# A change to a kernel

A Trainium2 kernel in raw Bass. Each change is traced through the code before it is run; then its result is given, and at the end why.

## The inputs

From the reference program:

~~~python
D_MODEL = 1024
BATCH = 1
SEQ = 512
DEPTH = 1
DEC_BATCH = 1
DEC_SEQ = 64
PAST_LEN = 512
CHUNK = 64
SSM_WIDTH = D_MODEL
SSM_GROUP = 16
SSM_GROUPS = SSM_WIDTH // SSM_GROUP
SSM_STATE = 64
N_HEADS = 16
HEAD_DIM = 64
N_KV_HEADS = 4
Q_PER_KV = N_HEADS // N_KV_HEADS
ATT_WIDTH = N_HEADS * HEAD_DIM
KV_WIDTH = N_KV_HEADS * HEAD_DIM
WINDOW = 128
WIN_CHUNKS = WINDOW // CHUNK
N_MEM = 256
X_HEADS = 4
X_HEAD_DIM = D_MODEL // X_HEADS
X_WIDTH = X_HEADS * X_HEAD_DIM
D_FF = 4 * D_MODEL
EPS = 1e-6
NEG_INF = -1e30
OFF_Q = SSM_WIDTH
OFF_K = OFF_Q + ATT_WIDTH
OFF_V = OFF_K + KV_WIDTH
OFF_GS = OFF_V + KV_WIDTH
OFF_GA = OFF_GS + D_MODEL
IN_WIDTH = OFF_GA + D_MODEL
kernel_name = "hybrid_s5_swa_streaming_step"
~~~

The reference program's inputs, by name, type and shape:

~~~text
x_prompt: float32 [1, 512, 1024]
x_sample: float32 [1, 64, 1024]
mem_prompt: float32 [1, 256, 1024]
cache_win_k: float32 [1, 1, 128, 4, 64]
cache_win_v: float32 [1, 1, 128, 4, 64]
state_ssm_re: float32 [1, 1, 64, 64]
state_ssm_im: float32 [1, 1, 64, 64]
cache_mem_k: float32 [1, 1, 256, 4, 256]
cache_mem_v: float32 [1, 1, 256, 4, 256]
norm_mix_pre: float32 [1, 1024]
norm_mix_post: float32 [1, 1024]
w_in: float32 [1, 1024, 4608]
ssm_a_re: float32 [1, 64, 64]
ssm_a_im: float32 [1, 64, 64]
ssm_log_dt: float32 [1, 64]
ssm_b_re: float32 [1, 64, 64, 16]
ssm_b_im: float32 [1, 64, 64, 16]
ssm_c_re: float32 [1, 64, 16, 64]
ssm_c_im: float32 [1, 64, 16, 64]
ssm_d: float32 [1, 1024]
w_glu: float32 [1, 1024, 1024]
attn_sinks: float32 [1, 16]
p_ssm: float32 [1, 1024, 1024]
p_att: float32 [1, 1024, 1024]
w_out: float32 [1, 1024, 1024]
norm_x_pre: float32 [1, 1024]
norm_x_post: float32 [1, 1024]
norm_mem: float32 [1, 1024]
w_xq: float32 [1, 1024, 1024]
w_xk: float32 [1, 1024, 1024]
w_xv: float32 [1, 1024, 1024]
w_xo: float32 [1, 1024, 1024]
norm_ff_pre: float32 [1, 1024]
norm_ff_post: float32 [1, 1024]
w_ff1: float32 [1, 1024, 4096]
w_ff2: float32 [1, 4096, 1024]
~~~

## The kernel

This version passes the check below. Parts that the changes do not touch are left out, as marked.

~~~python
import math
from contextlib import ExitStack
import concourse.bass as bass
from concourse import mybir
F32 = mybir.dt.float32
F32R = mybir.dt.float32r
I32 = mybir.dt.int32
ACT = mybir.ActivationFunctionType
ALU = mybir.AluOpType
AX = mybir.AxisListType
P = 128
D = 1024
KT = D // P
TP, TS = 512, 64
TT = TP + TS
# ... lines 16 to 21 left out
PAIRS = 32
# ... lines 23 to 30 left out
C3 = TWO_PI - C1 - C2
T_Z, T_PATT, T_GLU, T_PSSM, T_WOUT = 0, 36, 44, 52, 60
T_XK, T_XV, T_XQ, T_XO, T_FF = 68, 76, 84, 92, 100
# ... lines 34 to 39 stand in the diff
            "ssm_d")
class Chain:
    def __init__(self, eng, sem):
        self.eng, self.sem, self.base, self.k, self.i, self.per = eng, sem, 0, 0, None, 0
# ... lines 44 to 54 left out
def build(nc, a):
    ds = bass.ds
    ctx = ExitStack()
    with ctx:
        def at(off, name, shape, dt=F32):
            with ExitStack() as s:
                if off:
                    s.enter_context(nc.sbuf_tensor(f"below_{name}", [P, off // 4], F32))
                return s.enter_context(nc.sbuf_tensor(name, shape, dt))
# ... lines 64 to 77 left out
        fin = at(2528, "fin", [P, 2, PAIRS, 2])
        init = at(3040, "init", [P, 2, PAIRS])
        a4init = at(3296, "a4init", [P, 2, PAIRS])
# ... lines 81 to 104 left out
        Q0 = Z0 + 8 * TT * 4
        q4 = at(Q0, "q4", [P, 4, TT // CH, 2 * CH])
        K0 = Z0 + 16 * TT * 4
        xin = at(Q0, "xin", [P, 5, D])
        xn = at(Z0, "xn", [P, 2, D])
        xsq = [at(X0 + i * 4096, f"xsq{i}", [P, D]) for i in range(4)] + [at(N0, "xsq4", [P, D])]
        craw = at(Q0 + 20480, "craw", [P, 2, 8, HD])
        st5 = at(Q0 + 24576, "st5", [PAIRS, 5, P])
        vecs = at(Q0 + 27136, "vecs", [64, P])
# ... lines 114 to 121 left out
        btab = nxt("btab", [P, 2, 16, PAIRS])
        ctab = nxt("ctab", [P, 2, PAIRS, 16])
        pw = nxt("pw", [P, 2, 5, PAIRS])
# ... lines 125 to 128 left out
        dz = at(off[0], "dz", [P, 32, PAIRS])
# ... lines 130 to 136 left out
        braw = at(off[0], "braw", [PAIRS, 2, P, 16])
# ... lines 138 to 151 left out
        fb = at(N0 + 4 * TT * 4, "fb", [P, 2, SB, PAIRS])
        npwi = at(N0 + 4 * TT * 4 + 1024, "npwi", [P, 5, PAIRS])
        thl = at(N0 + 4 * TT * 4 + 1664, "thl", [P, 3, PAIRS])
# ... lines 155 to 172 left out
        fout = nxt("fout", [PAIRS, 4, P])
# ... lines 174 to 177 left out
        m1 = at(Q0, "m1", [P, KT, TT])
# ... lines 179 to 209 left out
        xT = at(Q0, "xT", [P, 4, D])
# ... lines 211 to 214 left out
        fL = at(A0 + KT * (TT + TS) * 4, "fL", [P, KT, TP], F32R)
        g1 = at(N0, "g1", [P, D])
        g2 = at(N0 + 4096, "g2", [P, D])
# ... lines 218 to 224 stand in the diff
        stmp = at(Z0 + 34816 + 4608, "stmp", [P, 4, HT])
        p_1 = at(N0 + 9216, "p_1", [P, HT])
        p_16 = at(N0 + 10368, "p_16", [P, HT])
# ... lines 228 to 234 left out
        sp_ = ctx.enter_context(nc.psum_tensor("sp", [P, 4, 512], F32))
# ... lines 236 to 253 left out
        def sem(name):
            return ctx.enter_context(nc.semaphore(name))
# ... lines 256 to 262 left out
        w_loaded = [sem(f"w_loaded{s}") for s in range(5)]
# ... lines 264 to 274 left out
        wl_done = sem("wl_done")
        gemm_done = sem("gemm_done")
        evac_act = sem("evac_act")
        evac_dve = sem("evac_dve")
        in_h = sem("in_h")
        in_l = sem("in_l")
# ... lines 281 to 287 stand in the diff
        xh_done = sem("xh_done")
        xl_done = sem("xl_done")
        g_ps = sem("g_ps")
        g_cp = sem("g_cp")
        st_ps = sem("st_ps")
# ... lines 293 to 299 stand in the diff
        xtab_cp = sem("xtab_cp")
        toep_cp = sem("toep_cp")
        u_stored = sem("u_stored")
# ... lines 303 to 305 left out
        y_loaded = sem("y_loaded")
        xm_cp = sem("xm_cp")
# ... lines 308 to 314 stand in the diff
        h_ready = sem("h_ready")
        y_ps = sem("y_ps")
# ... lines 317 to 374 left out
        xnr_ready = sem("xnr_ready")
# ... lines 376 to 378 left out
        th_ready = sem("th_ready")
        yh_ready = sem("yh_ready")
# ... lines 381 to 387 stand in the diff
        kept = sem("kept")
        joined = sem("joined")
# ... lines 390 to 418 left out
        ROW_BANKS = ({0: sp_[:, 0:2], 1: sp_[:, 0:2], "h": sp_[:, 2:4], 2: sp_[:, 0:2], 3: sp_[:, 2:4]},
# ... lines 420 to 422 left out
        def raw_slot(t):
            if t >= T_FF + 16 and (t - T_FF) % 16 < 8:
# ... lines 425 to 435 stand in the diff
            return n + 16 * seven_done(n)
# ... lines 437 to 447 stand in the diff
            return {"RA": (0, 0, 8), "T1": (2, 0, 4), "T3": (2, 4, 8), "T2": (1, 0, 4), "RB1": (3, 0, 4),
                    "T4": (3 if p % 2 else 1, 4, 8)}[name]
        def operand_source(p, name):
            if name == "RA":
# ... lines 452 to 462 stand in the diff
            return out22_done, 4 * (q - 1) + p + 1
        def out_done(g, c, u):
# ... lines 465 to 467 left out
            n = order.index(u)
# ... lines 469 to 488 left out
        ACT_BEFORE = {T_Z: 0, T_PATT: 36, T_GLU: 36, T_PSSM: 44, T_XK: 44, T_XQ: 52}
        DVE_BEFORE = {T_Z: 0, T_PATT: 0, T_GLU: 8, T_PSSM: 8, T_WOUT: 16, T_XK: 16, T_XQ: 16, T_XO: 24, T_FF: 24}
        block = ctx.enter_context(nc.Block())
        @block.sync
        def _(sp):
            def load_w(t, s, src):
                if not isinstance(t, int):
                    sp.wait_ge(wl_done, t - 1)
                elif t >= 2:
                    assert s == raw_slot(t)
                    sp.wait_ge(wl_done, slot_free(t))
                sp.dma_start(wraw[s][:], src).then_inc(w_loaded[s], 16)
            for i, (t0, n) in enumerate(tok):
                src = a["x_prompt"][0, t0:t0 + n, :] if i < 4 else a["x_sample"][0]
                sp.dma_start(xin[0:n, i, :], src).then_inc(x_loaded[i], 16)
# ... lines 504 to 508 left out
            for i, name in enumerate(("ssm_a_re", "ssm_a_im", None, "state_ssm_re", "state_ssm_im")):
                if name:
                    src = a[name][0] if len(a[name].shape) == 3 else a[name][0, 0]
                    sp.dma_start(st5[:, i, :], src.rearrange("(r g) p -> r (g p)", g=2)).then_inc(st5_loaded, 16)
            sp.dma_start(dz[0:PAIRS, 31, 0:2], a["ssm_log_dt"][0].rearrange("(r g) -> r g", g=2)).then_inc(st5_loaded, 16)
# ... lines 514 to 520 left out
            with nc.allow_non_contiguous_dma(reason="16 sinks, once"):
                for j in range(2):
                    for par in range(2):
                        src = a["attn_sinks"][0].rearrange("(r j p) -> j p r", j=2, p=2)[j, par]
                        sp.dma_start(sink[64 * j:64 * j + 64, par::2], src.partition_broadcast(64)).then_inc(sink_loaded, 16)
# ... lines 526 to 540 left out
                            sp.dma_start(z[r:r + 16, m, :].rearrange("k (s c) -> k s c", s=SB),
                                         y_away[m, 64 * jj:64 * jj + 64, (2 * b + g) * NB:(2 * b + g + 1) * NB]
                                         .rearrange("(s k) c -> k s c", k=16)).then_inc(y_loaded, 16)
# ... lines 544 to 550 stand in the diff
                if t >= 19 and (t - 16) % 3 == 0:
                    m = (t - 16) // 3
                    sp.wait_ge(y_ps, m)
# ... lines 554 to 556 left out
            for t0, name in ((T_PATT, "p_att"), (T_GLU, "w_glu"), (T_PSSM, "p_ssm"), (T_WOUT, "w_out"), (T_XK, "w_xk"),
                             (T_XV, "w_xv"), (T_XQ, "w_xq"), (T_XO, "w_xo")):
                for j in range(8):
                    if t0 in (T_WOUT, T_XK, T_XV, T_XO):
                        c, i, w = j // 4, j % 4, raw_slot(t0 + j)
                        if t0 + j == T_XK + 4:
                            sp.wait_ge(gemm_done, T_XK)
                        else:
                            sp.wait_ge(wl_done, slot_free(t0 + j))
                        sp.dma_start(wraw[w][:].rearrange("p (k a) c -> p k (a c)", k=2),
                                     w_of[name][:, 2 * i:2 * i + 2, 512 * c:512 * c + 512]).then_inc(w_loaded[w], 16)
# ... lines 568 to 622 left out
                    if t0 == T_XQ and j == 5:
                        sp.wait_ge(xnr_ready, 5)
                        sp.dma_start(smv[:], a["cache_mem_v"][0, 0].rearrange("(m p) h d -> p m (h d)", p=P)).then_inc(smv_loaded, 16)
            for q in range(QUARTERS):
                for j in range(8):
                    t = T_FF + 16 * q + j
                    src = w_of["w_ff1"][:, :, 1024 * q + j * P:1024 * q + (j + 1) * P]
                    if q == 0:
                        load_w(t, j % 2, src)
# ... lines 632 to 648 stand in the diff
                for j in range(8):
# ... lines 650 to 657 stand in the diff
                        sp.wait_ge(wl_done, operand_at(q, 3, "T4"))
                        sp.dma_start(xT[:], x2_away[:]).then_inc(x2_back, 16)
                    sp.dma_start(wraw[j % 2][:].rearrange("p (k a) c -> p k (a c)", k=2),
                                 w_ff2[:, 8 * q + 2 * i:8 * q + 2 * i + 2, 512 * c:512 * c + 512]).then_inc(w_loaded[j % 2], 16)
# ... lines 662 to 671 left out
        @block.gpsimd
        def _(pool):
# ... lines 674 to 690 left out
            def bk(ap, shape):
                return ap.unsqueeze(len(ap.shape)).broadcast_to(shape)
            def phase_args(m):
                sh = [P, PB, NB]
                th = bk(thl[:, 0, ds(PB * m, PB)], sh)
                tl = bk(thl[:, 1, ds(PB * m, PB)], sh)
                ci = cidx[:].unsqueeze(1).broadcast_to(sh)
# ... lines 698 to 704 left out
                g.tensor_tensor(e0, e0, e1, ALU.add).then_inc(earg_ready, 1)
            def in_table(m):
# ... lines 707 to 709 left out
                for c, (f0, f1, op) in enumerate(((0, 1, ALU.subtract), (1, 0, ALU.add))):
                    for i, (f, b) in enumerate(((f0, 0), (f1, 1))):
                        fa = fb[:, f, :, ds(PB * m, PB)].rearrange("p s j -> p j s").unsqueeze(3).broadcast_to(sh)
                        ba = btab[:, b, :, ds(PB * m, PB)].rearrange("p k j -> p j k").unsqueeze(2).broadcast_to(sh)
# ... lines 714 to 718 left out
            def out_table(m):
# ... lines 720 to 724 left out
                for c, (f0, f1, op) in enumerate(sets):
                    for i, (f, b) in enumerate((f0, f1)):
                        fa = f[:, :, ds(PB * m, PB)].rearrange("p s j -> p j s").unsqueeze(3).broadcast_to(sh)
                        ca = ctab[:, b, ds(PB * m, PB), :].unsqueeze(2).broadcast_to(sh)
# ... lines 729 to 735 left out
            def e_table(m):
                if m >= 2:
                    pool.wait_ge(h_ready, m - 1)
                pool.wait_ge(trig_ready, m + 1)
                e0 = earg[:, 0].rearrange("p (j c) -> p j c", j=PB)
# ... lines 741 to 751 stand in the diff
                    phase_args(m)
                out_table(m)
                e_table(m)
# ... lines 755 to 770 left out
                pool.wait_ge(kx_ready, half + 3)
            for n in range(9):
                pool.wait_ge(rden_ready, n + 1)
# ... lines 774 to 806 stand in the diff
                else:
                    pool.wait_ge(ff2_evac, 37 + u)
                g.tensor_tensor(o_tile(u, c), o_tile(u, 0) if c == 0 else s_tile(u), gff[:, 512 * c:512 * c + 512], ALU.mult) \
# ... lines 810 to 818 left out
        @block.scalar
        def _(act):
            seq = Chain(act, act_seq)
            s_ = nc.scalar
            def split_h(t, j):
                if isinstance(t, int):
                    w = raw_slot(t)
                    act.wait_ge(w_loaded[w], 16 * raw_uses(t))
                else:
                    w = j % 2
                    act.wait_ge(w_loaded[w], 8 * (t - w) + 16)
                if not isinstance(t, int):
                    act.wait_ge(gemm_done, t - 3)
                elif t >= T_FF + 16 and 8 <= (t - T_FF) % 16 < 11:
                    act.wait_ge(gemm_done, product_at((t - T_FF) // 16, 3, ("RA1", "T2", "T3")[(t - T_FF) % 16 - 8]))
                elif t >= 4 and t != T_FF + 2:
# ... lines 835 to 870 left out
            def cut_h(dst, src):
                n_raw[0] += 1
                act.wait_ge(raw_ready, n_raw[0])
                s_.activation(dst, src, ACT.Copy).then_inc(in_h, 1)
            def evac_z(t, j):
# ... lines 876 to 881 left out
                elif t < 2:
# ... lines 883 to 886 left out
                elif t < 8:
                    s_.activation(z[:, t, :].rearrange("p (s h c) -> p h c s", s=SB, h=2),
                                  result(j).rearrange("p h (c s) -> p h c s", s=SB), ACT.Copy).then_inc(evac_act, 1)
# ... lines 890 to 896 stand in the diff
                seq(last)
                last = s_.activation(turns[:], turns[:], ACT.Identity, bias=magic[:, 1:2])
                if m < 2:
                    last.then_inc(turns_ready, 1)
            def products(m):
                act.wait_ge(e_ready, m)
                for i in range(2):
                    for j in range(PB):
                        last = s_.activation(earg[:, i, j * NB:(j + 1) * NB], cidx[:], ACT.Copy,
                                             scale=thl[:, i, PB * m + j:PB * m + j + 1])
                last.then_inc(turns_ready, 1)
            def trig(m):
                act.wait_ge(earg_ready, m + 1)
                if m >= 2:
                    act.wait_ge(h_ready, m - 1)
                for j in range(PB):
                    s_.activation(rho[m % 2][:, j, :], cmask[:], ACT.Copy, scale=thl[:, 2, PB * m + j:PB * m + j + 1])
# ... lines 914 to 917 left out
            for t in range(8):
                split_h(t + AHEAD, t + AHEAD)
                if t == 0:
                    evac_z(0, 0)
                    act.wait_ge(st_ps, 1)
                    s_.activation(dz[:, 0:5, :], sp_[:, 3, 0:160].rearrange("p (i r) -> p i r", i=5), ACT.Copy).then_inc(st_cp, 1)
# ... lines 924 to 926 left out
                if t == 1:
                    act.wait_ge(st_ps, 2)
                    for c in range(2):
                        for q in range(2):
                            src = sp_[0:64, 2 * c + q, :].rearrange("p (r g k) -> p g r k", g=2, k=16)
                            for h in range(2):
                                last = s_.activation(ctab[64 * h:64 * h + 64, c, 16 * q:16 * q + 16, :], src[:, h], ACT.Copy)
                    last.then_inc(st_cp, 1)
                    act.wait_ge(st_cp, 2)
                    s_.activation(dz[:, 5], dz[:, 2], ACT.Exp).then_inc(disc_a, 1)
# ... lines 937 to 943 stand in the diff
                    s_.activation(dz[:, 12], dz[:, 9], ACT.Sin, scale=-0.5, bias=halfpi[:, 0:1]).then_inc(disc_a, 1)
                if t >= 2:
                    evac_z(t, t)
# ... lines 947 to 1056 left out
            s_.activation(fout[:], sp_[0:PAIRS, :, KV + P:512], ACT.Copy).then_inc(va_cp, 1)
# ... lines 1058 to 1148 left out
            def square_out(g, c, u, n):
                act.wait_ge(*out_done(g, c, u))
                src = out_tile(g, c, u)
                done, i = ((ss0_ready, 0), (ss1_ready, 1))[c]
                s_.activation(ndump[g][0:src.shape[0], 0:512], src, ACT.Square, accum_out=stat(i, u)).then_inc(done, 1)
# ... lines 1154 to 1204 left out
            for j in range(16):
# ... lines 1206 to 1208 left out
                if j in (6, 7, 12, 13):
                    key_copy((6, 7, 12, 13).index(j))
# ... lines 1211 to 1213 left out
                if j in (1, 4, 9, 10, 14):
                    n = (1, 4, 9, 10, 14).index(j)
# ... lines 1216 to 1323 left out
                  .then_inc(root5_ready, 1)
            def operand_h(q, p, name):
                if name in ("RA", "RB1"):
# ... lines 1327 to 1333 stand in the diff
                    act.wait_ge(gemm_done, g_count(T_FF + 16 * q))
                elif p:
                    act.wait_ge(gemm_done, product_at(q, p - 1, "RA1" if name == "RA" else name))
                else:
                    act.wait_ge(gemm_done, g_count(T_FF + 16 * q - {"RA": 3, "T2": 2, "T4": 2, "T1": 1, "T3": 1, "RB1": 0}[name]))
                i, k0, k1 = operand_place(p, name)
                s_.activation(wH[i][:, k0:k1, :], operand_source(p, name), ACT.Copy).then_inc(wh_done, 1)
            def keep(q, p, name):
                product, dst, bank, use = {"p1": ("RA0", p_1, 0, "12"), "p16": ("T2", p_16, 0, "11"),
                                           "p5": ("T1", p_5, 2, "21")}[name]
                act.wait_ge(gemm_done, product_at(q, p, product))
                if 4 * q + p > 4:
                    act.wait_ge(joined, join_at(q, p, use)[1] - 3)
                s_.activation(dst[:], PAIR_BANK[p % 2][bank], ACT.Copy).then_inc(kept, 1)
            def out_22(q, p):
                act.wait_ge(gemm_done, product_at(q, p, "T4"))
                s_.activation(raw[:, 0, HT:TT], PAIR_BANK[p % 2][0], ACT.Relu).then_inc(out22_done, 1)
# ... lines 1351 to 1364 left out
            def sum_h(i):
# ... lines 1366 to 1368 left out
                src = (sq, raw, stmp, raw)[i - 1]
                dst = bH[:, 0:4, HT:TT] if i == 1 else sumH[(0, 1, 0, 2)[i - 1]][:]
                s_.activation(dst, four(src), ACT.Copy).then_inc(sumh_done, 1)
            for q in range(QUARTERS):
# ... lines 1373 to 1379 stand in the diff
                    if p:
# ... lines 1381 to 1398 stand in the diff
                    pair_square(q, 3, 1)
                    pair_square(q, 3, 0)
# ... lines 1401 to 1409 left out
                for j in range(8):
                    t = T_FF + 8 + 16 * q + j
# ... lines 1412 to 1418 stand in the diff
                            sum_h(i)
            for u in range(4):
# ... lines 1421 to 1428 left out
        @block.vector
        def _(dve):
            seq = Chain(dve, dve_seq)
            v = nc.vector
            def split_l(t, j):
                w = raw_slot(t) if isinstance(t, int) else j % 2
                dve.wait_ge(wh_done, w_count(t + 1) if isinstance(t, int) else t + 1)
                high, low = halves_of(t, j)
                v.tensor_tensor(low[:], wraw[w][:], high[:], ALU.subtract).then_inc(wl_done, 1)
# ... lines 1438 to 1442 left out
            def cut_l(dst, src, h):
                n_in[0] += 1
                dve.wait_ge(in_h, n_in[0])
                v.tensor_tensor(dst, src, h, ALU.subtract).then_inc(in_l, 1)
# ... lines 1447 to 1483 left out
            row_l(3)
            row_l(4)
# ... lines 1486 to 1492 stand in the diff
            def tt(out, x0, x1, op):
                seq(v.tensor_tensor(out, x0, x1, op))
            for t in range(8):
                split_l(t + AHEAD, t + AHEAD)
                if t == 1:
# ... lines 1498 to 1507 left out
                    v.scalar_tensor_tensor(d(9), d(8), -1.0, d(8), ALU.mult, ALU.max).then_inc(disc_v, 1)
# ... lines 1509 to 1512 left out
                if t == 2:
                    tt_ = v.tensor_scalar(d(17), d(8), 4.0 / TWO_PI, None, ALU.mult)
                    seq(tt_)
                    seq(v.tensor_scalar(d(18), d(17), MAGIC, MAGIC, ALU.add, ALU.subtract))
# ... lines 1517 to 1523 stand in the diff
                    seq(v.tensor_scalar(d(19), d(19), -2.0, 1.0, ALU.mult, ALU.add))
                    tt(d(20), d(11), d(12), ALU.mult)
# ... lines 1526 to 1537 left out
                if t == 4:
# ... lines 1539 to 1555 left out
                    seq(v.tensor_copy(init[:], dz[:, 3:5, :]))
                    tt(d(21), pw[:, 0, 4, :], init[:, 0], ALU.mult)
                    tt(d(22), pw[:, 1, 4, :], init[:, 1], ALU.mult)
                    tt(a4init[:, 0], d(21), d(22), ALU.subtract)
                    tt(d(21), pw[:, 0, 4, :], init[:, 1], ALU.mult)
                    tt(d(22), pw[:, 1, 4, :], init[:, 0], ALU.mult)
                    dve.wait_ge(const_ready, 1)
                    dve.wait_ge(g_cp, 1)
# ... lines 1564 to 1570 stand in the diff
                return ap[:, ds(PB * m, PB)].unsqueeze(2)
            def turn_in(m):
                dve.wait_ge(v_ps, m + 1)
# ... lines 1574 to 1584 left out
                for i, c in ((0, 0), (2, 1)):
                    w = rot[:, i, :, NBP:NBP + 1]
                    last = v.tensor_tensor(w, w, b4(a4init[:, c], m), ALU.add)
                seq(last)
            def scan_and_turn(m):
# ... lines 1590 to 1606 left out
                start = init[:, :, PB * m:PB * m + PB].unsqueeze(3)
# ... lines 1608 to 1615 left out
            def ssm_step(m):
# ... lines 1617 to 1620 left out
                if m == 7:
                    seq(v.tensor_tensor(bias[:], dist[:].unsqueeze(1).broadcast_to([P, 8, 192]),
                                        slope[:].unsqueeze(2).broadcast_to([P, 8, 192]), ALU.mult))
# ... lines 1624 to 1666 left out
            def band_step(n, b):
# ... lines 1668 to 1676 left out
                elif n < 7:
# ... lines 1678 to 1741 left out
            def out_gain(g, c, u):
                if c == 0:
                    dve.wait_ge(ss0_ready, 5 * g + (5 if u == "h" else u + 1))
                else:
                    dve.wait_ge(ss1_ready, 5 * g + ROWS.index(u) + 1)
                src = out_tile(g, c, u)
                v.tensor_tensor(o_row(g, u)[:, 512 * c:512 * c + 512], src, (g1, g3)[g][0:src.shape[0], 512 * c:512 * c + 512], ALU.mult) \
# ... lines 1749 to 1762 left out
            def row_xn(g, u, n):
# ... lines 1764 to 1766 left out
                v.scalar_tensor_tensor(o_row(g, u), x_row(u), stat(7, u), (g2, g4)[g][0:rows], ALU.mult, ALU.mult) \
                 .then_inc(xnr_ready, 1)
# ... lines 1769 to 1801 left out
            for j in range(16):
# ... lines 1803 to 1809 left out
                if j in (2, 5, 10, 11, 14):
                    n = (2, 5, 10, 11, 14).index(j)
# ... lines 1812 to 1836 left out
            def head_norm(h):
                dve.wait_ge(xp_ready, h + 1)
                seq(v.reciprocal(rden[:, h % 2, 0:4], den[:, h % 2, 0:4]))
                v.tensor_tensor(pch[:], pch[:], rden[:, h % 2, 0:4].unsqueeze(2).broadcast_to([P, 4, NMEM]), ALU.mult).then_inc(xn_ready, 1)
            def sample_norm():
                dve.wait_ge(xp_ready, 5)
                seq(v.reciprocal(rden[:, 0, 4:6], den[:, 0, 4:6]))
                v.tensor_tensor(pcs[:], pcs[:], rden[:, 0, 4:6].unsqueeze(2).broadcast_to([P, 2, NMEM]), ALU.mult).then_inc(xn_ready, 1)
# ... lines 1845 to 1949 left out
            def operand_l(q, p, name):
                dve.wait_ge(wh_done, operand_at(q, p, name))
                i, k0, k1 = operand_place(p, name)
                v.tensor_tensor(wL[i][:, k0:k1, :], operand_source(p, name), wH[i][:, k0:k1, :], ALU.subtract).then_inc(wl_done, 1)
# ... lines 1954 to 1958 left out
            def out_12(q, p):
                dve.wait_ge(*kept_at(q, p, "p1"))
                dve.wait_ge(gemm_done, product_at(q, p, "RA1"))
                dve.wait_ge(raw_ready, N_RAW + 8 * q + 2 * p)
                v.tensor_tensor(raw[:, 0, 0:HT], PAIR_BANK[p % 2][1], p_1[:], ALU.add).then_inc(joined, 1)
            def out_21(q, p):
                dve.wait_ge(*kept_at(q, p, "p5"))
                dve.wait_ge(gemm_done, product_at(q, p, "T3"))
                v.tensor_tensor(raw[:, 1, HT:TT], p_5[:], PAIR_BANK[p % 2][0], ALU.subtract).then_inc(joined, 1)
            def out_11(q, p):
                dve.wait_ge(*kept_at(q, p, "p16"))
                dve.wait_ge(gemm_done, product_at(q, p, "RB1"))
                v.tensor_tensor(raw[:, 1, 0:HT], PAIR_BANK[p % 2][2], p_16[:], ALU.subtract).then_inc(joined, 1)
# ... lines 1972 to 2003 left out
                    v.tensor_tensor(sumL[2][:], s3r, sumH[2][:], ALU.subtract).then_inc(suml_done, 1)
            for q in range(QUARTERS):
# ... lines 2006 to 2024 stand in the diff
                        operand_l(q, p + 1, "T3")
                    else:
                        split_l(T_FF + 16 * q + 10, 2)
# ... lines 2028 to 2034 stand in the diff
                for j in range(0 if q else 8):
                    t = T_FF + 16 * q + j
# ... lines 2037 to 2048 left out
                    v.tensor_tensor(fL[:, j, :], sq[:, j % 2, 0:TP], fH[:, j, 0:TP], ALU.subtract).then_inc(in_l, 1)
                for j in range(8):
                    t = T_FF + 8 + 16 * q + j
# ... lines 2052 to 2058 stand in the diff
                    if j == 3 or (j == 7 and q < QUARTERS - 1):
                        for n in range(5):
                            evac_unit(q, j // 4, n)
# ... lines 2062 to 2069 left out
        @block.tensor
        def _(pe):
            mm = nc.tensor.matmul
            tr = nc.tensor.transpose
            def gemm(t, j, xh, xl, free, ready=None, cols=((0, HT), (HT, HT)), middle=None, later=None):
                pe.wait_ge(wl_done, t + 1)
                if free is not None:
                    pe.wait_ge(*free)
# ... lines 2078 to 2103 left out
                    last = mm(gp[:, 2 + t, 0:320], w[:, k, :], y[:, k, 256:TT], start=(n == 0), stop=(n == 3 * KT - 1))
                last.then_inc(gemm_done, 1)
            def turn_vectors():
# ... lines 2107 to 2113 stand in the diff
            def turn_rows(i):
                t0, n = tok[i]
                pe.wait_ge(xnt_ready, i + 1)
# ... lines 2117 to 2133 left out
            first_half(0, (wl_done, 1), wL[0], aH)
# ... lines 2135 to 2139 left out
            first_half(1, (wl_done, 2), wL[1], aH)
# ... lines 2141 to 2146 left out
            def z_slab(t, j, ready=None, middle=None, later=None):
                free = (evac_act, 2 if t == 2 else t - 1)
                gemm(t, j, aH, aL, free, ready, ((0, 256), (256, 320)) if isinstance(t, int) and 8 <= t < 16 else ((0, HT), (HT, HT)), middle, later)
            for t in range(8):
# ... lines 2151 to 2160 left out
                if t == 2:
                    pe.wait_ge(b_loaded, 32)
                    pe.wait_ge(st_cp, 2)
                    for c in range(2):
                        for k in range(16):
                            last = tr(sp_[:, c, k * PAIRS:(k + 1) * PAIRS], braw[:, c, :, k], ident[0:PAIRS, 0:PAIRS])
# ... lines 2167 to 2299 left out
            def last_turns():
# ... lines 2301 to 2308 left out
                for w in range(2):
                    for c in range(2):
                        tr(sp_[0:PAIRS, 2 * w + c, KV + P:512], fin[:, c, :, w], ident[:])
# ... lines 2312 to 2334 left out
            def patt_half(j, h, part=slice(0, 2)):
# ... lines 2336 to 2338 left out
                pe.wait_ge(wl_done, t + 1)
# ... lines 2340 to 2352 left out
            def band_step(n, b, wide, v_wide, v_narrow, scores, meanwhile=None):
# ... lines 2354 to 2377 left out
                for piece in (("wide",) if wide else ()) + ("narrow",):
# ... lines 2379 to 2382 left out
                    for kv in range(4):
                        c = slice(kv * HD, (kv + 1) * HD)
                        for par in range(2):
                            dst = sp_[64 * par:64 * par + 64, 2, kv * P:(kv + 1) * P]
                            st = dict(start=(kv == 0 and (piece == "wide" or not wide)),
# ... lines 2388 to 2415 left out
            for j in range(8):
                free = (evac_dve, 8 + j - 1) if j < 2 else (evac_act, ACT_BEFORE[T_GLU] + j - 1)
                gemm(T_GLU + j, j, bH, bL, free, IN_Y if j == 0 else None)
            for j in range(8):
                free = (evac_act, ACT_BEFORE[T_PSSM] + j - 1) if j < 2 else (evac_dve, 8 + j - 1)
                gemm(T_PSSM + j, j, aH, aL, free, IN_Y2 if j == 0 else None)
# ... lines 2422 to 2438 left out
            def turn_row(g, u, n):
                pe.wait_ge(xnr_ready, 5 * g + n)
# ... lines 2441 to 2447 left out
                bank = ROW_BANKS[g][u]
                for k in range(KT):
                    last = tr(bank[:, k // 4, (k % 4) * P:(k % 4) * P + rows], o_row(g, u)[:, k * P:(k + 1) * P], ident[0:rows, 0:rows])
                last.then_inc(rows_ps, 1)
            for i in range(4):
                pe.wait_ge(wl_done, T_WOUT + i + 1)
# ... lines 2454 to 2466 left out
            for i in range(2):
                pe.wait_ge(wl_done, T_WOUT + 4 + i + 1)
# ... lines 2469 to 2475 left out
            pe.wait_ge(wl_done, T_WOUT + 8)
# ... lines 2477 to 2493 left out
            for j in range(16):
                n, i = j // 4, j % 4
                pe.wait_ge(wl_done, T_XK + j + 1)
# ... lines 2497 to 2510 left out
                if j in (5, 6, 11, 12):
                    key_turn((5, 6, 11, 12).index(j))
                if j in (0, 4, 8, 9, 13):
                    r = (0, 4, 8, 9, 13).index(j)
# ... lines 2515 to 2546 left out
            def head_turn(h):
# ... lines 2548 to 2550 left out
                elif h < 3:
# ... lines 2552 to 2589 left out
            for j in range(8):
                free = (evac_act, ACT_BEFORE[T_XQ] + 2 * (j - 1)) if j < 2 else (evac_dve, DVE_BEFORE[T_XQ] + j - 1)
                gemm(T_XQ + j, j, aH, aL, free)
# ... lines 2593 to 2610 left out
            for i in range(4):
                pe.wait_ge(wl_done, T_XO + i + 1)
# ... lines 2613 to 2620 left out
            for i in range(2):
                pe.wait_ge(wl_done, T_XO + 4 + i + 1)
# ... lines 2623 to 2631 left out
            pe.wait_ge(wl_done, T_XO + 8)
# ... lines 2633 to 2654 left out
            for j in range(4):
                pe.wait_ge(wl_done, T_FF + j + 1)
# ... lines 2657 to 2684 left out
            def begin(j):
                pe.wait_ge(wl_done, T_FF + j + 1)
# ... lines 2687 to 2690 left out
            def pair_products(q, p):
                lower = slice(0, HT)
                upper = slice(HT, TT)
# ... lines 2694 to 2700 stand in the diff
                    if name == "T2":
                        pe.wait_ge(*kept_at(q, p, "p1"))
                    if name == "T3":
                        pe.wait_ge(*kept_at(q, p, "p16"))
                    if name == "RB1":
                        pe.wait_ge(*kept_at(q, p, "p5"))
                    if name == "T4":
                        pe.wait_ge(*join_at(q, p, "21"))
                    i, k0, _ = operand_place(p, operand)
                    k0 += 4 * (name == "RA1")
                    (yH, yL), kk, c = left[name]
                    for k in range(4):
                        for w, y in ((wH[i], yH), (wH[i], yL), (wL[i], yH)):
                            last = mm(bank[name], w[:, k0 + k, :], y[:, kk + k, c],
                                      start=(name in ("RA0", "RA1", "T1") and k == 0 and w is wH[i] and y is yH),
# ... lines 2716 to 2731 left out
            def ff2(q, c):
# ... lines 2733 to 2745 left out
                for i in range(1 if (q, c) == (3, 1) else 4):
                    t = T_FF + 16 * q + 8 + 4 * c + i
                    s = (4 * c + i) % 4
                    pe.wait_ge(wl_done, w_count(t + 1))
# ... lines 2750 to 2759 left out
            def last_units():
                for n, u in enumerate(UNITS):
                    for i in range(1, 4):
                        if n == 0:
                            pe.wait_ge(wl_done, w_count(T_FF + 16 * 3 + 12 + i + 1))
# ... lines 2765 to 2770 left out
            for q in range(QUARTERS):
# ... lines 2772 to 2800 left out
~~~

## The check

Each version is built for the chip and then run in the instruction-level simulator with its race detector on. The run must end, and the outputs must be finite and agree with the reference within bounds. A version can fail by a data race, a semaphore race, a deadlock, NaN or inf, wrong values, a read of memory that it has not written, or a refusal by the build. The simulator fills memory that was never written with NaN and refuses most reads of bytes that still belong to an earlier tile. The race detector takes semaphore waits and drains, with what follows from them, as order. Queue order serves between TensorE's matmuls and transposes, except in the row-tile case below; on another engine it does not order a compute instruction's write after an earlier compute instruction's read, whatever the distance. It also counts as data races, when nothing orders them, two engines on one PSUM bank and 32-partition quadrant, reads included; two matmuls from different row tiles of one tiling mode into one bank and quadrant; and two Pool instructions in which different Q7 cores both read or both write the same 16 partitions, the cores being counted from each operand's start partition. A wait on an engine's compute instruction covers its earlier compute instructions. Most reads of SBUF or PSUM bytes last written under another tensor's name are refused, padding included.

## Change 1, to the kernel above

~~~diff
--- before.py
+++ after.py
@@ -34,6 +34,7 @@
 QUARTERS = 4
 T_END = T_FF + 16 * QUARTERS
 AHEAD = 3
+STEP_READY, PHASE_READY, TURNS_READY, FACTORS_READY = 1, 2, 3, 4
 SSM_SLABS = {m: list(range(12 + 3 * m, 15 + 3 * m)) for m in range(8)}
 G_MIX_PRE, G_MIX_POST, G_X_PRE, G_X_POST, G_MEM, G_FF_PRE, G_FF_POST, G_D = range(8)
 VEC_ROWS = ("norm_mix_pre", "norm_mix_post", "norm_x_pre", "norm_x_post", "norm_mem", "norm_ff_pre", "norm_ff_post",
@@ -218,7 +219,7 @@
         g3 = at(X0, "g3", [P, D])
         g4 = at(X0 + 4096, "g4", [P, D])
         gff = at(S0 + 36864, "gff", [P, D])
-        comb = at(Q0 + 8192, "comb", [P, 4, 4 * P])
+        wsum = at(Q0 + 8192, "wsum", [P, 2, 4 * P])
         s_at = (X0, X0 + 9216, Z0 + 34816)
         sumH = [at(o, f"sumH{i}", [P, 4, HT], F32R) for i, o in enumerate(s_at)]
         sumL = [at(o + 4608, f"sumL{i}", [P, 4, HT], F32R) for i, o in enumerate(s_at)]
@@ -281,7 +282,6 @@
         raw_ready = sem("raw_ready")
         const_ready = sem("const_ready")
         ones_ready = sem("ones_ready")
-        dt_ready = sem("dt_ready")
         xr_ready = sem("xr_ready")
         xnt_ready = sem("xnt_ready")
         xnt_ps = sem("xnt_ps")
@@ -293,7 +293,6 @@
         st_cp = sem("st_cp")
         disc_v = sem("disc_v")
         disc_a = sem("disc_a")
-        coef_ready = sem("coef_ready")
         tab_ready = sem("tab_ready")
         x_tab = sem("x_tab")
         tab_ps = sem("tab_ps")
@@ -308,7 +307,6 @@
         turned_loaded = sem("turned_loaded")
         earg_ready = sem("earg_ready")
         turns_ready = sem("turns_ready")
-        thl_ready = sem("thl_ready")
         trig_ready = sem("trig_ready")
         e_ready = sem("e_ready")
         v_ps = sem("v_ps")
@@ -381,7 +379,8 @@
         unit_ps = sem("unit_ps")
         x2_stored = sem("x2_stored")
         x2_back = sem("x2_back")
-        comb_ready = sem("comb_ready")
+        chain_added = [sem(f"chain_added{i}") for i in range(2)]
+        t3_added = sem("t3_added")
         sum_ready = sem("sum_ready")
         sumh_done = sem("sumh_done")
         suml_done = sem("suml_done")
@@ -425,11 +424,10 @@
                 return t % 2 + 3 * ((t - T_FF) % 4 // 2)
             return (0, 1, 2)[(t - T_XK - 2) % 3] if T_XK + 2 <= t < T_XV + 6 else t % 2
         def raw_uses(t):
-            return sum(raw_slot(i) == raw_slot(t) for i in range(t + 1))
+            return sum(1 + (i >= T_FF + 16 and (i - T_FF) % 16 in (1, 3, 5, 7)) for i in range(t + 1) if raw_slot(i) == raw_slot(t))
         def slot_free(t):
             return w_count(max(i for i in range(t) if raw_slot(i) == raw_slot(t)) + 1)
-        PRODUCTS = ("RA0", "RA1", "T2", "T1", "T3", "RB1", "T4")
-        OPERANDS = ("RA", "T2", "T1", "T3", "RB1", "T4")
+        PRODUCTS = ("RA0", "RA1", "T1", "T2", "T3", "RB1", "T4")
         def seven_done(n):
             return max(0, (n - T_FF - 8) // 16)
         def w_count(n):
@@ -437,11 +435,17 @@
         def g_count(n):
             return n + 20 * seven_done(n)
         def operand_at(q, p, name):
-            return w_count(T_FF + 16 * q) + 6 * p + OPERANDS.index(name) + 1
+            if name == "T4":
+                return w_count(T_FF + 16 * q) + (6 * p + 7 if p < 3 else 24)
+            if p:
+                return w_count(T_FF + 16 * q) + 6 * p + {"RA": 0, "T1": 2, "T3": 3, "RB1": 4, "T2": 5}[name]
+            return w_count(T_FF + 16 * q) + ("RA", "T1", "T3", "T2", "RB1").index(name) + 1
         def product_at(q, p, name):
             return g_count(T_FF + 16 * q) + 7 * p + PRODUCTS.index(name) + 1
-        def comb_at(q, p, name):
-            return 4 * (4 * (q - 1) + p) + ("T3", "T2", "T1", "T4").index(name) + 1
+        def added_at(q, p, name):
+            if name == "T3":
+                return t3_added, 16 * (4 * (q - 1) + p + 1)
+            return chain_added[p % 2], 16 * (3 * (2 * (q - 1) + p // 2) + ("T1", "T2", "T4").index(name) + 1)
         def pair_raw(p):
             return (wraw[3], wraw[4]) if p % 2 else (wraw[0], wraw[1])
         def operand_place(p, name):
@@ -452,11 +456,13 @@
                 return pair_raw(p)[0][:]
             if name == "RB1":
                 return pair_raw(p)[1][:, 4:8, :]
-            return comb[:, ("T1", "T3", "T2", "T4").index(name), :].rearrange("p (k c) -> p k c", k=4)
+            if name == "T3":
+                return pair_raw(p)[1][:, 0:4, :]
+            return wsum[:, p % 2, :].rearrange("p (k c) -> p k c", k=4)
         PAIR_BANK = ((sp_[:, 1, 0:HT], sp_[:, 2, 0:HT], sp_[:, 3, 0:HT]),
                      (gp[:, 1, 0:HT], gp[:, 0, 0:HT], gp[:, 2, 0:HT]))
         def kept_at(q, p, name):
-            return kept, 3 * (4 * (q - 1) + p) + ("p1", "p16", "p5").index(name) + 1
+            return kept, 3 * (4 * (q - 1) + p) + ("p1", "p5", "p16").index(name) + 1
         def join_at(q, p, name):
             return joined, 3 * (4 * (q - 1) + p) + ("12", "21", "11").index(name) + 1
         def last_at(q, p):
@@ -544,7 +550,7 @@
             for t in range(10, 36):
                 load_w(t, t % 2, w_of["w_in"][:, :, t * P:(t + 1) * P])
                 if t == 13:
-                    sp.wait_ge(coef_ready, 1)
+                    sp.wait_ge(disc_v, FACTORS_READY)
                     sp.wait_ge(u_stored, 16 * 8)
                     inputs_by_time(0)
                     inputs_by_time(1)
@@ -632,17 +638,17 @@
                         continue
                     p = j // 2
                     if p >= 2:
-                        sp.wait_ge(wl_done, operand_at(q, p - 2, "RB1"))
-                        sp.wait_ge(comb_ready, comb_at(q, p - 2, "T4"))
+                        sp.wait_ge(wl_done, operand_at(q, p - 2, "T4"))
                     elif p == 0:
                         sp.wait_ge(wl_done, slot_free(t))
-                    elif q == 1:
+                    elif q > 1:
+                        sp.wait_ge(wl_done, operand_at(q - 1, 3, "T4"))
+                    if q == 1 and p < 2:
                         sp.wait_ge(x2_stored, 16)
                         sp.wait_ge(xnr_ready, 10)
-                    else:
-                        sp.wait_ge(wl_done, operand_at(q - 1, 3, "RB1"))
-                        sp.wait_ge(comb_ready, comb_at(q - 1, 3, "T4"))
                     sp.dma_start(pair_raw(p)[j % 2][:], src).then_inc(w_loaded[raw_slot(t)], 16)
+                    if j % 2:
+                        sp.dma_start(operand_source(p, "T1"), src[:, 0:4, :]).then_inc(w_loaded[raw_slot(t)], 16)
                 if q == 0:
                     sp.wait_ge(x2_ready, 10)
                     sp.dma_start(x2_away[:], xT[:]).then_inc(x2_stored, 16)
@@ -650,8 +656,7 @@
                     c, i = j // 4, j % 4
                     t = T_FF + 8 + 16 * q + j
                     if q and j < 2:
-                        sp.wait_ge(wl_done, operand_at(q, 2, "RB1"))
-                        sp.wait_ge(comb_ready, comb_at(q, 2, "T4"))
+                        sp.wait_ge(wl_done, operand_at(q, 2, "T4"))
                     else:
                         sp.wait_ge(wl_done, slot_free(t))
                     if q == QUARTERS - 1 and j == 4:
@@ -741,11 +746,11 @@
                 e1 = earg[:, 1].rearrange("p (j c) -> p j c", j=PB)
                 g.tensor_tensor(ei[m % 2][:], e0, e1, ALU.mult).then_inc(e_ready, 1)
                 pool.wait_ge(e_ready, m + 1)
-            pool.wait_ge(thl_ready, 1)
+            pool.wait_ge(disc_v, TURNS_READY)
             pool.wait_ge(st_cp, 3)
             pool.wait_ge(in_h, KT)
             phase_args(0)
-            pool.wait_ge(coef_ready, 1)
+            pool.wait_ge(disc_v, FACTORS_READY)
             for m in range(PAIRS // PB):
                 in_table(m)
                 if m >= 2:
@@ -774,33 +779,34 @@
                 if n:
                     pool.wait_ge(inv_ps, n)
                 g.tensor_copy(rdenx[:], rden[:, n % 2, :].unsqueeze(2).broadcast_to([P, 8, HD])).then_inc(rdenx_ready, 1)
-            pool.wait_ge(x2_stored, 16)
-            pool.wait_ge(xnr_ready, 10)
-            def combine(q, p):
+            def pair_of(n):
+                return 1 + n // 4, n % 4
+            def first_sums(n):
+                q, p = pair_of(n)
                 ra, rb = pair_raw(p)
                 t = T_FF + 16 * q + 2 * p
-                def free(name):
-                    if p:
-                        pool.wait_ge(wl_done, operand_at(q, p - 1, name))
-                    elif q > 1:
-                        pool.wait_ge(wl_done, operand_at(q - 1, 3, name))
-                def block(name):
-                    return operand_source(p, name)
                 for e in range(2):
                     pool.wait_ge(w_loaded[raw_slot(t + e)], 16 * raw_uses(t + e))
-                free("T3")
-                g.tensor_tensor(block("T3"), rb[:, 4:8, :], rb[:, 0:4, :], ALU.add).then_inc(comb_ready, 1)
-                free("T2")
-                pool.wait_ge(comb_ready, comb_at(q, p, "T3"))
-                g.tensor_tensor(block("T2"), block("T3"), ra[:, 0:4, :], ALU.add).then_inc(comb_ready, 1)
-                free("T1")
-                g.tensor_tensor(block("T1"), rb[:, 0:4, :], ra[:, 0:4, :], ALU.add).then_inc(comb_ready, 1)
-                free("T4")
-                pool.wait_ge(comb_ready, comb_at(q, p, "T2"))
-                g.tensor_tensor(block("T4"), block("T2"), ra[:, 4:8, :], ALU.add).then_inc(comb_ready, 1)
-            for q in range(1, QUARTERS):
-                for p in range(4):
-                    combine(q, p)
+                g.dma_start(operand_source(p, "T1"), ra[:, 0:4, :], accum_op=ALU.add).then_inc(chain_added[p % 2], 16)
+                if n:
+                    pool.wait_ge(*added_at(*pair_of(n - 1), "T3"))
+                g.dma_start(operand_source(p, "T3"), rb[:, 4:8, :], accum_op=ALU.add).then_inc(t3_added, 16)
+            def second_sum(n):
+                q, p = pair_of(n)
+                pool.wait_ge(wl_done, operand_at(q, p, "T1"))
+                g.dma_start(operand_source(p, "T2"), pair_raw(p)[1][:, 4:8, :], accum_op=ALU.add).then_inc(chain_added[p % 2], 16)
+            def third_sum(n):
+                q, p = pair_of(n)
+                pool.wait_ge(wl_done, operand_at(q, p, "T2"))
+                g.dma_start(operand_source(p, "T4"), pair_raw(p)[0][:, 4:8, :], accum_op=ALU.add).then_inc(chain_added[p % 2], 16)
+            for n in range(0, 12, 4):
+                first_sums(n)
+                second_sum(n)
+                for i in range(n, n + 3):
+                    first_sums(i + 1)
+                    third_sum(i)
+                    second_sum(i + 1)
+                third_sum(n + 3)
             def gain(u, c):
                 if c == 0:
                     pool.wait_ge(ssq_ready, u + 1)
@@ -890,7 +896,7 @@
                 else:
                     s_.activation(halves(z[:, t, :]), result(j), ACT.Copy).then_inc(evac_act, 1)
             def whole_turns(m):
-                act.wait_ge(earg_ready, m) if m else act.wait_ge(thl_ready, 1)
+                act.wait_ge(earg_ready, m) if m else act.wait_ge(disc_v, TURNS_READY)
                 for j in range(PB):
                     last = s_.activation(turns[:, j, :], cidx[:], ACT.Identity, bias=magic[:, 0:1],
                                          scale=thl[:, 0, PB * m + j:PB * m + j + 1])
@@ -937,7 +943,7 @@
                 if t == 2:
                     act.wait_ge(st_ps, 3)
                     s_.activation(btab[:].rearrange("p c k r -> p c (k r)"), sp_[:, 0:2, :], ACT.Copy).then_inc(st_cp, 1)
-                    act.wait_ge(disc_v, 1)
+                    act.wait_ge(disc_v, PHASE_READY)
                     s_.activation(dz[:, 10], dz[:, 6], ACT.Exp)
                     s_.activation(thl[:, 2], dz[:, 6], ACT.Exp, scale=4.0)
                     s_.activation(dz[:, 11], dz[:, 8], ACT.Sin, scale=0.5)
@@ -1327,7 +1333,7 @@
                     t = T_FF + 16 * q + 2 * p + (name == "RB1")
                     act.wait_ge(w_loaded[raw_slot(t)], 16 * raw_uses(t))
                 else:
-                    act.wait_ge(comb_ready, comb_at(q, p, name))
+                    act.wait_ge(*added_at(q, p, name))
                 if name == "T4" and p >= 2:
                     act.wait_ge(gemm_done, product_at(q, p - 2, "T4"))
                 elif name == "T4" and p == 1:
@@ -1373,7 +1379,6 @@
                 for p in range(4 if q else 0):
                     if p == 0:
                         operand_h(q, 0, "RB1")
-                        operand_h(q, 0, "T4")
                     else:
                         pair_square(q, p - 1, 1)
                     keep(q, p, "p1")
@@ -1381,18 +1386,18 @@
                         pair_square(q, p - 1, 0)
                     if p < 3:
                         operand_h(q, p + 1, "RA")
-                    else:
+                    operand_h(q, p, "T4")
+                    if p == 3:
                         split_h(T_FF + 16 * q + 8, 0)
+                    keep(q, p, "p5")
+                    if p < 3:
+                        operand_h(q, p + 1, "T1")
                     keep(q, p, "p16")
                     if p < 3:
-                        operand_h(q, p + 1, "T2")
+                        for name in ("T3", "RB1", "T2"):
+                            operand_h(q, p + 1, name)
                     else:
                         split_h(T_FF + 16 * q + 9, 1)
-                    keep(q, p, "p5")
-                    if p < 3:
-                        for name in ("T1", "T3", "RB1", "T4"):
-                            operand_h(q, p + 1, name)
-                    else:
                         split_h(T_FF + 16 * q + 10, 2)
                     out_22(q, p)
                 if q:
@@ -1412,7 +1417,7 @@
                     if j + AHEAD < 8:
                         split_h(t + AHEAD, j + AHEAD)
                     elif j == 7 and q < QUARTERS - 1:
-                        for name in OPERANDS[0:4]:
+                        for name in ("RA", "T1", "T3", "T2"):
                             operand_h(q + 1, 0, name)
                     if q == 0 and j in (2, 3, 5):
                         for i in {2: (1, 2), 3: (3,), 5: (4,)}[j]:
@@ -1486,7 +1491,7 @@
             n_in[0] = KT
             dve.wait_ge(st5_loaded, 80)
             v.tensor_copy(st5[:, 2, :].rearrange("r (g p) -> r g p", g=2),
-                          dz[0:PAIRS, 31, 0:2].unsqueeze(2).broadcast_to([PAIRS, 2, 64])).then_inc(dt_ready, 1)
+                          dz[0:PAIRS, 31, 0:2].unsqueeze(2).broadcast_to([PAIRS, 2, 64])).then_inc(disc_v, 1)
             split_l(2, 2)
             def d(i):
                 return dz[:, i]
@@ -1517,7 +1522,7 @@
                     tt(d(17), d(17), d(18), ALU.subtract)
                     seq(v.tensor_scalar(d(18), d(17), 2.0 ** 15, MAGIC, ALU.mult, ALU.add))
                     seq(v.tensor_scalar(thl[:, 0], d(18), MAGIC, 2.0 ** -15, ALU.subtract, ALU.mult))
-                    v.tensor_tensor(thl[:, 1], d(17), thl[:, 0], ALU.subtract).then_inc(thl_ready, 1)
+                    v.tensor_tensor(thl[:, 1], d(17), thl[:, 0], ALU.subtract).then_inc(disc_v, 1)
                 if t == 3:
                     dve.wait_ge(disc_a, 2)
                     tt(d(19), d(11), d(11), ALU.mult)
@@ -1564,7 +1569,7 @@
                     seq(v.reduce_sum(d(26)[:, 0:16], ident[:].rearrange("p (w k) -> p k w", k=16), axis=AX.X))
                     seq(v.tensor_tensor(dmat[:], gains[:, 8 * G_D:8 * G_D + 8].unsqueeze(2).broadcast_to([P, 8, 16]),
                                         d(26)[:, 0:16].unsqueeze(1).broadcast_to([P, 8, 16]), ALU.mult))
-                    v.tensor_tensor(a4init[:, 1], d(21), d(22), ALU.add).then_inc(coef_ready, 1)
+                    v.tensor_tensor(a4init[:, 1], d(21), d(22), ALU.add).then_inc(disc_v, 1)
                     dve.wait_ge(st_ps, 3)
                     v.memset(hs[:, :, :, 0:1], 0.0).then_inc(y_evac, 1)
             def b4(ap, m):
@@ -2006,19 +2011,17 @@
                 for p in range(4 if q else 0):
                     if p == 0:
                         operand_l(q, 0, "RB1")
-                        operand_l(q, 0, "T4")
                     else:
                         pair_low(q, p - 1, 1)
                         pair_low(q, p - 1, 0)
                     if p < 3:
                         operand_l(q, p + 1, "RA")
+                    out_12(q, p)
+                    operand_l(q, p, "T4")
+                    if p < 3:
+                        operand_l(q, p + 1, "T1")
                     else:
                         split_l(T_FF + 16 * q + 8, 0)
-                    out_12(q, p)
-                    if p < 3:
-                        operand_l(q, p + 1, "T2")
-                        operand_l(q, p + 1, "T1")
-                    else:
                         split_l(T_FF + 16 * q + 9, 1)
                     out_21(q, p)
                     if p < 3:
@@ -2028,7 +2031,7 @@
                     out_11(q, p)
                     if p < 3:
                         operand_l(q, p + 1, "RB1")
-                        operand_l(q, p + 1, "T4")
+                        operand_l(q, p + 1, "T2")
                 if q:
                     pair_low(q, 3, 1)
                     pair_low(q, 3, 0)
@@ -2052,7 +2055,7 @@
                     if j + AHEAD < 8:
                         split_l(t + AHEAD, j + AHEAD)
                     elif j == 7 and q < QUARTERS - 1:
-                        for name in OPERANDS[0:4]:
+                        for name in ("RA", "T1", "T3", "T2"):
                             operand_l(q + 1, 0, name)
                     if q == 0 and j in (0, 1, 2, 4, 5, 6):
                         form_sums(j)
@@ -2107,7 +2110,7 @@
                 pe.wait_ge(vecs_loaded, 128)
                 tr(sp_[:, 2, 0:64], vecs[:], ident[0:64, 0:64]).then_inc(g_ps, 1)
                 pe.wait_ge(st5_loaded, 80)
-                pe.wait_ge(dt_ready, 1)
+                pe.wait_ge(disc_v, STEP_READY)
                 for i in range(5):
                     last = tr(sp_[:, 3, i * PAIRS:(i + 1) * PAIRS], st5[:, i, :], ident[0:PAIRS, 0:PAIRS])
                 last.then_inc(st_ps, 1)
@@ -2694,7 +2697,7 @@
                 left = {"RA0": ((bH, bL), 0, lower), "RA1": ((bH, bL), 4, lower), "T4": ((bH, bL), 4, upper),
                         "T1": ((bH, bL), 0, upper), "T2": ((sumH[0], sumL[0]), 0, lower), "T3": ((sumH[1], sumL[1]), 0, lower),
                         "RB1": ((sumH[2], sumL[2]), 0, lower)}
-                bank = dict(zip(PRODUCTS, (PAIR_BANK[p % 2][i] for i in (0, 1, 0, 2, 0, 2, 0))))
+                bank = dict(zip(PRODUCTS, (PAIR_BANK[p % 2][i] for i in (0, 1, 2, 0, 0, 2, 0))))
                 for name in PRODUCTS:
                     operand = {"RA0": "RA", "RA1": "RA"}.get(name, name)
                     pe.wait_ge(wl_done, operand_at(q, p, operand))
~~~

### Trace

1. Hunks in order.
- Constants 1 to 4 name levels of `disc_v`.
- `comb` [P,4,512] becomes `wsum` [P,2,512] at Q0+8192.
- `dt_ready`, `coef_ready`, `thl_ready` and `comb_ready` go; `chain_added[2]` and `t3_added` come.
- `raw_uses` counts 2 for odd j<8 from quarter 1. `PRODUCTS` puts T1 before T2. `operand_at`, `added_at`, `operand_source` and `kept_at` are renumbered.
- SP: new waits, and a second load per odd slab into `wsum`.
- Pool: sums become accumulating DMAs.
- ACT, DVE: T4 moves into its own pair, with keeps and operands reordered. PE: the bank tuple is permuted.

2. `disc_v`. Every printed increment is on DVE: the st5 copy gives 1, `d(9)` at t=1 gives 2, `thl[:, 1]` at t=2 gives 3, `a4init[:, 1]` at t=4 gives 4. The waits are PE 1, ACT 2, Pool and ACT 3, Pool and SP 4, each on its former producer. One in-order engine makes the increments, so no wait can be met by another. The former `wait_ge(disc_v, 1)` after `d(9)` agrees with a single earlier increment. Closed on the printed lines.

3. Operand numbers against DVE order. Before the pair loop: RA 1, T1 2, T3 3, T2 4. Trip p=0: RB1 5, RA(1) 6, T4(0) 7, T1(1) 8, T3(1) 9, RB1(1) 10, T2(1) 11. The formula gives 6p+{0,2,3,4,5} for p=1, that is 6, 8, 9, 10, 11, and T4(0)=7. Trip p=2 starts at RA(3)=18, then T4(2)=19, T1 20, T3 21, RB1 22, T2 23. Trip p=3 has T4(3)=24, then slabs 8, 9, 10 as 25, 26, 27. `seven_done` adds 16 per quarter over 8 slabs, total 24, so slab 8 is 25. ACT issues the same sequence: RA, T4, T1, T3, RB1, T2, then at p=3 T4, slab 8, slab 9, slab 10. Both match.

4. Does the arithmetic survive? Formerly T3 = rb_hi+rb_lo, T2 = T3+ra_lo, T1 = rb_lo+ra_lo, T4 = T2+ra_hi. Now `wsum` starts as rb_lo from DRAM (`src[:, 0:4, :]` at odd j), then +ra_lo gives T1, +rb_hi gives T2, +ra_hi gives T4. T3 is rb_lo += rb_hi in place. RB1 reads rb[4:8], which is never a destination. Because `wsum` has its own copy of rb_lo, the in-place T3 cannot corrupt T1. The values are equal up to rounding.

5. Are the accumulations ordered? The Trainium skill's DMA page says an accumulate reads its destination and writes it later, so the earlier DMA's full semaphore must be waited for. T1 follows `w_loaded[...] >= 16 * raw_uses`. For pair 0 of quarter 1 the odd slab counts 2, and both its loads add 16, so only both landings satisfy it. `second_sum` waits wl_done at T1; DVE's T1 cut waits ACT's, and ACT waited `chain_added` at T1. T2 is therefore issued after T1 landed and was read. `third_sum` waits wl_done at T2 likewise. Closed.

6. Can increments mix? `chain_added[0]` in quarter 1: pair 0 gives 16, 32, 48; pair 2 gives 64, 80, 96; quarter 2 pair 0 gives 112. The formula 16*(3*(2(q-1)+p//2)+i+1) agrees. Pair 2's T1 needs pair 2's raw load, which SP issues after T4(0) was cut, hence after 48. `t3_added` increments are serialized by `added_at(*pair_of(n - 1), "T3")`. For `w_loaded[1]`, the next load waits for T4(p-2) or `slot_free`, so earlier increments have landed. No partial level is waited for.

7. Reuse of raw slots and `wsum`. SP waits T4(p-2) for p=2, 3. T4 is the last cut of the pair: RA, T1, T3, RB1, T2 all have lower numbers, and every sum's DMA read is followed by a cut that waited for its full count. For j=8, 9 of the second half T4(2)=19 frees wraw[0], wraw[1]. For quarter 2, pair 0 uses wsum[0], freed at 19 and well before `slot_free` of slab 15; pair 1 waits T4(3). Freed everywhere.

8. `wsum` under `xT`. `xT` spans Q0 to Q0+16384, `wsum` Q0+8192 to Q0+12288. At q=1, p=0 and p=1, SP waits `x2_stored` 16 and `xnr_ready` 10 before the first write; this is where Pool's removed waits went. Bytes are written under `wsum` before any read. `x2_back` is issued after T4(3), the last `wsum` read. Closed.

9. Operand buffers. T2 uses wH[1][0:4], T4 uses wH[1][4:8] or wH[3][4:8]. T4(2) waits product T4(0), T4(3) waits T4(1), T4(1) waits all gemms of the earlier quarter. Slabs 8, 9, 10 wait RA1, T2, T3 of pair 3. T4(2) in wH[1] precedes T2(3) on PE, and T1(3) in wH[2] precedes T3(3). All freed.

10. PSUM. Products RA0, RA1, T1, T2, T3, RB1, T4 use banks 0, 1, 2, 0, 0, 2, 0; start stays on the first write of each. `keep` p5 reads bank 2 after T1 while PE is in bank 0; RB1 waits for it. T2 waits p1, T3 waits p16, T4 waits join 21. Kept order on ACT is p1, p5, p16, as numbered. Could T1(p) meet `out_11(p-2)` in bank 2, now that T1 is earlier? PE waits wl_done at T1(p), which DVE gives in trip p-1, after `out_11(p-2)`. For p=0, any guard against the previous `evac_unit` reads is in left-out lines.

11. Deadlock, pair 0 to 2. Pool: first(0), second(0) needs 2, first(1) needs pair 1 loads (free of pair 0), third(0) needs 4, second(1) needs 8. DVE reaches 8 after T4(0)=7, given third(0). SP loads pair 2 at 7; Pool first(2), then third(1) needs 11, second(2) needs 14. DVE reaches 11 after `out_11(0)`, which needs product RB1(0): wl 5 and kept p5, both available. ACT's T2(1) needs second(1), already released by 8. Pair 3 loads at 13, third(3) needs 23. At p=3, DVE's slab 9 waits for ACT past keep p16, which needs product T2(3), wl 23, kept p1 and the earlier `out_11(2)`; `out_21` follows. Slab 10 needs T3(3), only kept p16. No cycle.

12. Legality. The skill gives accumulate during DMA to SWDGE, issued from GpSimd, which is the issuer. Both sides are [P,4,128], partition first, destinations named once. The dtype line of `wraw` is left out, but its loads from SP permit no cast. Space shrinks by 4096 bytes.

13. Weighing: no fault found. The riskiest access is the accumulate into `wsum` over bytes just read as T1 or T2, closed by `pool.wait_ge(wl_done, operand_at(q, p, "T1"))` and its T2 twin. Remaining doubt is in left-out lines that could use removed names or guard banks. The forecast is a pass.

Verdict before the run: it passes the check (chance of passing: 84 in 100).

### Result

The version passed the check. It also gave the right result on a Trainium2 chip.

## Why change 1 passed

A near version deadlocked:

~~~text
DeadlockException: Deadlock detected!
simulate(): machine quiescent with 32 timeline(s) still parked — deadlock:
  core 0 I-12059: parked on SemWait { wait: SyncWait { sync_type: semaphore, id: 243, ant_name: Some("kept"), wait_mode: sem_ge_imm, wait_value: Some(12), wait_reg: None }, receive_overhead_ns: 29 }
  core 0 I-2785: parked on SemWait { wait: SyncWait { sync_type: semaphore, id: 238, ant_name: Some("chain_added1"), wait_mode: sem_ge_imm, wait_value: Some(96), wait_reg: None }, receive_overhead_ns: 4 }
[cut]
~~~

From that version to this one:

~~~diff
--- before.py
+++ after.py
@@ -800,11 +800,12 @@
                 pool.wait_ge(wl_done, operand_at(q, p, "T2"))
                 g.dma_start(operand_source(p, "T4"), pair_raw(p)[0][:, 4:8, :], accum_op=ALU.add).then_inc(chain_added[p % 2], 16)
-            for n in range(13):
-                if n < 12:
-                    first_sums(n)
-                if n:
-                    third_sum(n - 1)
-                if n < 12:
-                    second_sum(n)
+            for n in range(0, 12, 4):
+                first_sums(n)
+                second_sum(n)
+                for i in range(n, n + 3):
+                    first_sums(i + 1)
+                    third_sum(i)
+                    second_sum(i + 1)
+                third_sum(n + 3)
             def gain(u, c):
                 if c == 0:
~~~

The easiest place to break is the quarter boundary in Pool's order. `first_sums(4)` waits `w_loaded` for quarter 2's first slabs. SP loads those only after quarter 1's second half, whose loads from j=2 wait `slot_free(t)`. That needs slab 8 cut, which ACT does only after `operand_h(q, p, "T4")` of pair 3, and that waits for `third_sum(3)`.

The near version ran `first_sums(n)` before `third_sum(n - 1)` at every n from 1 to 11. At n=4, Pool therefore waited for loads that depended on the sum still queued behind it. The message fits: `chain_added1` at 96 is 16*(3*1+2+1), quarter 1, pair 3, T4, likely ACT's wait. `kept` at 12 is 3*3+2+1, that pair's p16, likely PE's wait before T3, since ACT never reached the keep. The Pool and SP entries are cut from the message, so their part of the cycle is read from the code.

The passing version restarts at each quarter with `for n in range(0, 12, 4)` and ends it with `third_sum(n + 3)`, before the next `first_sums`. Inside a quarter, `first_sums(i + 1)` may precede `third_sum(i)`, because SP's wait for the pair's loads is at most T4 of pair p-2. The deciding rule is the code's wait order on in-order issuers. The accumulates are also ordered, by full-count waits as the DMA skill page requires.

The trace in hindsight. The forecast was right. Steps 5 to 7 did most: full-count waits order each accumulate, and T4(p-2) frees slots. Step 11 closed deadlock within a quarter, up to "third(3) needs 23", but concluded "No cycle" without walking `first_sums(4)` against `third_sum(3)`, the boundary where the near version hung. Its conclusion holds; the closing line, `third_sum(n + 3)`, was never cited. Step 10's p=0 bank guard, step 12's dtype and step 2's "printed increments" rested partly on left-out lines; the pass settles them for the checker, and the chip run gave the right result.

To carry over. When one queue interleaves work of successive pairs, walk the last pair of each outer trip too: a wait for the next trip's loads must not stand ahead of work that those loads need.
